# A change to a kernel

A Trainium2 kernel in Tile. Each change is traced through the code before it is run; then its result is given, and at the end why.

## The inputs

From the reference program:

~~~python
D_MODEL = 1024
BATCH = 1
SEQ = 2048
DEPTH = 1
PLE_DIM = 256
D_MIX = D_MODEL
FOX_HEADS = 8
FOX_HEAD_DIM = 64
FOX_WIDTH = FOX_HEADS * FOX_HEAD_DIM
MLSTM_HEADS = 4
MLSTM_HEAD_DIM = 128
MLSTM_WIDTH = MLSTM_HEADS * MLSTM_HEAD_DIM
CONV_WIDTH = 4
D_FF = 4 * D_MODEL
Q_BLOCK = 128
CHUNK = 128
EPS = 1e-6
IN_SIZES = (FOX_WIDTH, FOX_WIDTH, FOX_WIDTH, FOX_HEADS,
            MLSTM_WIDTH, MLSTM_WIDTH, MLSTM_WIDTH, MLSTM_HEADS, MLSTM_HEADS, MLSTM_WIDTH)
IN_COLS = int(sum(IN_SIZES))
IN_SPLITS = tuple(int(s) for s in np.cumsum(IN_SIZES)[:-1])
kernel_name = "hymba_fox_mlstm_sqrelu_ple"
_first_inputs = setup_inputs
~~~

The reference program's inputs, by name, type and shape:

~~~text
x: float32 [1, 2048, 1024]
p: float32 [1, 1, 2048, 256]
w_in: float32 [1, 1024, 3600]
b_fox_f: float32 [1, 8]
b_mlstm_i: float32 [1, 4]
b_mlstm_f: float32 [1, 4]
w_conv: float32 [1, 4, 1024]
g_mix: float32 [1, 1024]
g_fox_out: float32 [1, 512]
g_mlstm_out: float32 [1, 512]
w_out: float32 [1, 1024, 1024]
g_mlp: float32 [1, 1024]
w_up: float32 [1, 1024, 4096]
w_down: float32 [1, 4096, 1024]
w_ple: float32 [1, 256, 1024]
g_ple: float32 [1, 1024]
w_ple_gate: float32 [1, 1024, 1024]
g_final: float32 [1024]
~~~

## The kernel

This version passes the check below.

~~~python
from contextlib import ExitStack
import concourse.bass as bass
import concourse.bass_isa as bass_isa
import concourse.tile as tile
from concourse import mybir
from concourse.masks import make_identity
from concourse._compat import with_exitstack
F32 = mybir.dt.float32
F16 = mybir.dt.float16
BF16 = mybir.dt.bfloat16
I32 = mybir.dt.int32
AF = mybir.ActivationFunctionType
ALU = mybir.AluOpType
AX = mybir.AxisListType
PSUM = bass.MemoryType.PSUM
DRAM = bass.MemoryType.DRAM
P = 128
D = 1024
S = 2048
KT = D // P
NT = S // P
G = 4
GT = S // G
FH = 8
FD = 64
MH = 4
MD = 128
FF = 4096
PD = 256
EPS = 1e-6
YS = 2.0 ** 10
ZB = 4
SB = 3
RC = 2.0
SPB = 4
TOT = 60.0
LK = 3
DM = 8
LAG = 3
PHB = 4
PTB = 3
PD_ = 3
FE = 16.0
FT = 55.0
LN_P = 15 * 0.6931471805599453
FQ, FK, FV, FFG = 0, 512, 1024, 1536
MQ, MK, MV, MI, MF, MO = 1544, 2056, 2568, 3080, 3084, 3088
@with_exitstack
def hybrid_layer(ctx, tc, x, p, w_in, b_fox_f, b_mlstm_i, b_mlstm_f, w_conv, g_mix,
                 g_fox_out, g_mlstm_out, w_out, g_mlp, w_up, w_down, w_ple, g_ple,
                 w_ple_gate, g_final, out):
    nc = tc.nc
    V, A, T, PE, SP = nc.vector, nc.scalar, nc.gpsimd, nc.tensor, nc.sync
    x = x.flatten_outer_dims()
    p = p.rearrange("a b s d -> (a b s) d")
    w_in = w_in.rearrange("a k n -> (a k) n")
    w_out = w_out.rearrange("a k n -> (a k) n")
    w_up = w_up.rearrange("a k n -> (a k) n")
    w_down = w_down.rearrange("a k n -> (a k) n")
    w_ple = w_ple.rearrange("a k n -> (a k) n")
    w_ple_gate = w_ple_gate.rearrange("a k n -> (a k) n")
    out = out.flatten_outer_dims()
    const = ctx.enter_context(tc.tile_pool(name="const", bufs=1))
    small = ctx.enter_context(tc.tile_pool(name="small", bufs=2))
    wst = ctx.enter_context(tc.tile_pool(name="wst", bufs=1))
    whl = ctx.enter_context(tc.tile_pool(name="whl", bufs=2))
    tp = ctx.enter_context(tc.tile_pool(name="tp", bufs=4))
    dr = ctx.enter_context(tc.tile_pool(name="dr", bufs=1, space=DRAM))
    psz = ctx.enter_context(tc.tile_pool(name="psz", bufs=ZB, space=PSUM))
    def phase(name, bufs, space=None):
        kw = dict(space=space) if space is not None else dict(side="right")
        return tc.tile_pool(name=name, bufs=bufs, reuse_waits="tile", **kw)
    ident = const.tile([P, P], F32, name="ident")
    make_identity(nc, ident)
    mneg = const.tile([P, P], F32, name="mneg")
    V.memset(mneg, 0.0)
    T.affine_select(out=mneg, in_=mneg, pattern=[[1, P]], compare_op=ALU.is_ge, fill=-1e30,
                    base=0, channel_multiplier=-1)
    identb = const.tile([P, P], BF16, name="identb")
    V.tensor_copy(identb, ident)
    fneg = const.tile([P, P], BF16, name="fneg")
    V.memset(fneg, 0.0)
    T.affine_select(out=fneg, in_=fneg, pattern=[[-1, P]], compare_op=ALU.is_ge,
                    fill=-(2.0 ** 125), base=0, channel_multiplier=1)
    def rstd_of(v, w, name, c=1.0):
        r = small.tile([P, w], F32, tag="r_r%d" % w, name=name + "_r")
        t = small.tile([P, w], F32, tag="r_t%d" % w, name=name + "_t")
        V.tensor_scalar(t.bitcast(I32), v.bitcast(I32), 1, None, op0=ALU.logical_shift_right)
        V.tensor_scalar(r.bitcast(I32), t.bitcast(I32), -1.0, float(0x5f3759df),
                        op0=ALU.mult, op1=ALU.add)
        for k in (1.0, 1.0, c):
            V.tensor_mul(t, r, r)
            V.scalar_tensor_tensor(t, t, -0.5 * k, v, ALU.mult, ALU.mult)
            V.scalar_tensor_tensor(r, t, 1.5 * k, r, ALU.add, ALU.mult)
        return r
    def pow2_scale(mx, npart, name):
        al = small.tile([P, npart], F32, tag="w_al%d" % npart, name=name + "_al")
        T.partition_all_reduce(al, mx, P, bass_isa.ReduceOp.max)
        V.tensor_scalar_max(al, al, 2.0 ** -30)
        pw = small.tile([P, npart], F32, tag="w_pw%d" % npart, name=name + "_pw", bufs=6)
        V.tensor_scalar(pw.bitcast(I32), al.bitcast(I32), 0x7F800000, None, op0=ALU.bitwise_and)
        sc = small.tile([P, npart], F32, tag="w_sc%d" % npart, name=name + "_sc")
        V.reciprocal(sc, pw)
        V.tensor_scalar_mul(sc, sc, 2.0 ** 14)
        return pw, sc
    def w_load(w, cols, name, pool=None, k0=0, kn=KT):
        st = (pool or wst).tile([P, kn, len(cols), cols[0][1]], F32, tag="st",
                                name=name + "_st", bufs=1)
        for i, (c0, n) in enumerate(cols):
            SP.dma_start(out=st[:, :, i, :],
                         in_=w[k0 * P:(k0 + kn) * P, c0:c0 + n]
                         .rearrange("(k p) n -> p k n", p=P))
        return st
    def prep_w(w, cols, g, name, st=None, k0=0, kn=KT, hl=None):
        npart = len(cols)
        wd = cols[0][1]
        if st is None:
            st = w_load(w, cols, name, None, k0, kn)
        mx = small.tile([P, KT, npart], F32, tag="w_mx%d" % npart, name=name + "_mx")[:, 0:kn]
        V.tensor_reduce(mx, st, axis=AX.X, op=ALU.max, apply_absolute_value=True)
        gb = g[:, k0:k0 + kn].unsqueeze(2).to_broadcast([P, kn, npart])
        V.tensor_mul(mx, mx, gb)
        mp = small.tile([P, npart], F32, tag="w_mp%d" % npart, name=name + "_mp")
        V.tensor_reduce(mp, mx.rearrange("p k n -> p n k"), axis=AX.X, op=ALU.max,
                        apply_absolute_value=True)
        pw, sc = pow2_scale(mp, npart, name)
        gs = small.tile([P, KT, npart], F32, tag="w_gs%d" % npart, name=name + "_gs")[:, 0:kn]
        V.tensor_mul(gs, gb, sc.unsqueeze(1).to_broadcast([P, kn, npart]))
        T.tensor_mul(st, st, gs.unsqueeze(3).to_broadcast([P, kn, npart, wd]))
        big = npart * wd > 16
        if hl is None:
            hl = whl.tile([P, 2, kn, npart * wd], F16, tag="hl" if big else "hlg",
                          name=name + "_hl", bufs=2 if big else 1)
        sf = st.rearrange("p k n w -> p k (n w)")
        A.copy(hl[:, 0], sf)
        V.tensor_sub(hl[:, 1], sf, hl[:, 0])
        return hl, pw
    def prep_rows(w, r0, name, pool):
        st = wst.tile([P, 2, D], F32, tag="st", name=name + "_st", bufs=1)
        SP.dma_start(out=st, in_=w[r0:r0 + 256, :].rearrange("(k p) n -> p k n", p=P))
        mx = small.tile([P, 1], F32, tag="w_mp1", name=name + "_mx")
        V.tensor_reduce(mx, st, axis=AX.XY, op=ALU.max, apply_absolute_value=True)
        pw, sc = pow2_scale(mx, 1, name)
        hl = pool.tile([P, 2, 2, D], F16, tag="hl", name=name + "_hl")
        A.activation(hl[:, 0], st, AF.Copy, scale=sc)
        V.scalar_tensor_tensor(hl[:, 1], st, sc, hl[:, 0], ALU.mult, ALU.subtract)
        return hl, pw
    def scaled(pw, c, name, npart=2):
        r = small.tile([P, npart], F32, tag="inv%d" % npart, name=name, bufs=6)
        V.tensor_scalar_mul(r, pw, c)
        return r
    PASSES = ((0, 0), (0, 1), (1, 0))
    def sumsq(pool, acc, src, name):
        jk = pool.tile([P, GT], F32, tag="r", name=name, bufs=3)
        A.activation(jk[:, 0:src.shape[-1]], src, AF.Square, accum_out=acc)
    def norm_T(pool, yp, g, xs, nm, ss=None):
        yt = tp.tile([P, 2, KT, GT], F16, tag="T", name=f"{nm}t{g}")
        if ss is None:
            ss = small.tile([P, 4, 2], F32, tag="x_ss", name=f"{nm}ss{g}")
            for t in range(4):
                for i in range(2):
                    sumsq(pool, ss[:, t, i:i + 1], xs[t][:, i * GT:(i + 1) * GT],
                          f"{nm}jk{g}_{t}_{i}")
        sv = small.tile([P, 4], F32, tag="x_sv", name=f"{nm}sv{g}")
        V.tensor_add(sv, ss[:, :, 0], ss[:, :, 1])
        V.tensor_scalar(sv, sv, 1.0 / D, EPS, op0=ALU.mult, op1=ALU.add)
        rs = rstd_of(sv, 4, f"{nm}rs{g}", YS)
        for t in range(4):
            if t % 2 == 0:
                y2 = yp.tile([P, 2, 2, D], F16, tag="hl", name=f"{nm}y{g}_{t}")
            yy = y2[:, t % 2]
            A.activation(yy[:, 0], xs[t], AF.Copy, scale=rs[:, t:t + 1])
            V.scalar_tensor_tensor(yy[:, 1], xs[t], rs[:, t:t + 1], yy[:, 0],
                                   ALU.mult, ALU.subtract)
            SP.dma_start_transpose(
                out=yt.rearrange("p a k s -> p (a k) s")[:, :, t * P:(t + 1) * P],
                in_=yy.rearrange("p a d -> p (a d)"))
        return yt[:, 0], yt[:, 1]
    qk_cols = [[(MQ + h * MD, MD), (MK + h * MD, MD)] for h in range(MH)]
    vo_cols = [[(MV + h * MD, MD), (MO + h * MD, MD)] for h in range(MH)]
    yT = []
    sl = ctx.enter_context(phase("sl", 1))
    with phase("p0", 2) as p0:
        xs = []
        def x_load(n):
            for t in range(len(xs), len(xs) + n):
                xt = p0.tile([P, D], F32, tag="x", name=f"x_{t}", bufs=8)
                SP.dma_start(out=xt, in_=x[t * P:(t + 1) * P, :])
                xs.append(xt)
        def x_norm(g):
            yT.append(norm_T(p0, p0, g, xs[4 * g:4 * g + 4], "y"))
        x_load(4)
        grow = p0.tile([64, P], F32, name="grow", bufs=1)
        A.dma_start(out=grow[0:8, :], in_=g_mix.rearrange("a (k p) -> (a k) p", p=P))
        A.dma_start(out=grow[8:12, :], in_=g_fox_out.rearrange("a (k p) -> (a k) p", p=P))
        A.dma_start(out=grow[12:16, :], in_=g_mlstm_out.rearrange("a (k p) -> (a k) p", p=P))
        A.dma_start(out=grow[16:24, :], in_=g_mlp.rearrange("a (k p) -> (a k) p", p=P))
        A.dma_start(out=grow[24:32, :], in_=g_ple.rearrange("a (k p) -> (a k) p", p=P))
        A.dma_start(out=grow[32:64, :], in_=w_conv.rearrange("a j (k p) -> (a j k) p", p=P))
        gps = psz.tile([P, 512], F32, tag="z", name="gps")
        PE.transpose(out=gps[:, 0:64], in_=grow, identity=ident[0:64, 0:64])
        gt = const.tile([P, 64], F32, name="gt")
        V.tensor_copy(gt, gps[:, 0:64])
        g_mix_t, g_out_t, g_mlp_t, g_ple_t = (gt[:, 8 * i:8 * i + 8] for i in range(4))
        wc = gt[:, 32:64].rearrange("p (j k) -> p j k", j=4)
        brow = const.tile([P, 16], F32, name="brow")
        A.dma_start(out=brow[:, 0:8], in_=b_fox_f[0].partition_broadcast(P))
        A.dma_start(out=brow[:, 8:12], in_=b_mlstm_f[0].partition_broadcast(P))
        A.dma_start(out=brow[:, 12:16], in_=b_mlstm_i[0].partition_broadcast(P))
        st_qk = w_load(w_in, qk_cols[0], "wqk0", p0)
        x_load(4)
        st_vo = w_load(w_in, vo_cols[0], "wvo0")
        x_norm(0)
        w_qk0 = prep_w(w_in, qk_cols[0], g_mix_t, "wqk0", st_qk)
        x_load(4)
        x_norm(1)
        w_vo0 = prep_w(w_in, vo_cols[0], g_mix_t, "wvo0", st_vo)
        x_load(4)
        x_norm(2)
        x_norm(3)
    def z_feature(hl, m, g, name):
        ps = psz.tile([P, GT], F32, tag="z", name=name)
        i = 0
        for kt in range(KT):
            for a, b in PASSES:
                PE.matmul(ps, lhsT=hl[:, a, kt, m * P:(m + 1) * P], rhs=yT[g][b][:, kt, :],
                          start=i == 0, stop=i == 3 * KT - 1)
                i += 1
        return ps
    def z_token(hl, t, name, n=256):
        ps = psz.tile([P, GT], F32, tag="z", name=name)
        g, o = t // 4, (t % 4) * P
        i = 0
        for kt in range(KT):
            for a, b in PASSES:
                PE.matmul(ps[:, 0:n], lhsT=yT[g][b][:, kt, o:o + P], rhs=hl[:, a, kt, 0:n],
                          start=i == 0, stop=i == 3 * KT - 1)
                i += 1
        return ps
    crow = dr.tile([P, P], F32, name="crow")
    mrow = dr.tile([64, P], F32, name="mrow")
    mixd = dr.tile([KT, P, 2, S], F16, name="mixd")
    pled = dr.tile([S, D], F32, name="pled")
    wod = dr.tile([S, D], F32, name="wod")
    class Carve:
        def __init__(self, tiles):
            self.tiles, self.at = list(tiles), 0
        def tile(self, shape, dt, name):
            n = 1
            for d in shape[1:]:
                n *= d
            if self.at + n > self.tiles[0].shape[-1]:
                self.tiles.pop(0)
                self.at = 0
            r = self.tiles[0][0:shape[0], self.at:self.at + n]
            self.at += n
            if len(shape) == 3:
                r = r.rearrange("p (a b) -> p a b", a=shape[1])
            return r
    def gates(gp, gpp):
        ones = gp.tile([P, P], F32, name="ones")
        V.memset(ones, 1.0)
        tri = gp.tile([P, P], F32, name="tri")
        T.affine_select(out=tri, in_=ones, pattern=[[1, P]], compare_op=ALU.is_ge, fill=0.0,
                        base=0, channel_multiplier=-1)
        hlg, pwg = prep_w(w_in, [(FFG, 8), (MI, 8)], g_mix_t, "wg")
        invg = scaled(pwg, 2.0 ** -24, "invg")
        gz = gpp.tile([P, NT, 16], F32, tag="m", name="gz")
        for t in range(NT):
            g, o = t // 4, (t % 4) * P
            i = 0
            for kt in range(KT):
                for a, b in PASSES:
                    PE.matmul(gz[:, t, :], lhsT=yT[g][b][:, kt, o:o + P], rhs=hlg[:, a, kt, :],
                              start=i == 0, stop=i == 3 * KT - 1)
                    i += 1
        gl = gp.tile([P, NT, 16], F32, name="gl")
        V.tensor_mul(gl.rearrange("p t (n w) -> p t n w", n=2),
                     gz.rearrange("p t (n w) -> p t n w", n=2),
                     invg.unsqueeze(1).unsqueeze(3).to_broadcast([P, NT, 2, 8]))
        lx = gp.tile([P, NT, 12], F32, name="lx")
        V.tensor_add(lx[:, :, 0:8], gl[:, :, 0:8],
                     brow[:, 0:8].unsqueeze(1).to_broadcast([P, NT, 8]))
        V.tensor_add(lx[:, :, 8:12], gl[:, :, 12:16],
                     brow[:, 8:12].unsqueeze(1).to_broadcast([P, NT, 4]))
        gi = gp.tile([P, NT, 4], F32, name="gi")
        V.tensor_add(gi, gl[:, :, 8:12], brow[:, 12:16].unsqueeze(1).to_broadcast([P, NT, 4]))
        lxf = lx.rearrange("p t n -> p (t n)")
        na = gp.tile([P, NT * 12], F32, name="na")
        V.scalar_tensor_tensor(na, lxf, -1.0, lxf, ALU.mult, ALU.min)
        e0 = gp.tile([P, NT * 12], F32, name="e0")
        A.activation(e0, na, AF.Exp)
        e1 = gp.tile([P, NT * 12], F32, name="e1")
        V.tensor_scalar_max(e1, e0, 4.248354255291589e-18)
        A.activation(e1, e1, AF.Ln)
        V.scalar_tensor_tensor(e1, na, -40.0, e1, ALU.max, ALU.subtract)
        V.scalar_tensor_tensor(e0, e1, 1.0, e0, ALU.add, ALU.mult)
        V.tensor_scalar_add(e1, e0, 2.0)
        V.reciprocal(na, e1)
        V.tensor_mul(e0, e0, na)
        z2 = gp.tile([P, NT * 12], F32, name="z2")
        V.tensor_mul(z2, e0, e0)
        V.tensor_scalar_mul(e1, z2, 1.0 / 15)
        for k in (13, 11, 9, 7, 5, 3):
            V.scalar_tensor_tensor(e1, e1, 1.0 / k, z2, ALU.add, ALU.mult)
        V.scalar_tensor_tensor(e1, e1, 1.0, e0, ALU.add, ALU.mult)
        V.tensor_scalar_min(lxf, lxf, 0.0)
        lf = gp.tile([P, NT * 12], F32, name="lf")
        V.scalar_tensor_tensor(lf, e1, -2.0, lxf, ALU.mult, ALU.add)
        cps = gpp.tile([P, 2, 256], F32, tag="m", name="cps")
        PE.matmul(cps[:, 0, 0:NT * 12], lhsT=tri, rhs=lf, start=True, stop=True)
        PE.matmul(cps[:, 1, 0:NT * 12], lhsT=ones, rhs=lf, start=True, stop=True)
        bl = gp.tile([P, NT, 12], F32, name="bl")
        V.tensor_copy(bl, cps[:, 0, 0:NT * 12].rearrange("p (t n) -> p t n", n=12))
        tot = gp.tile([P, NT, 12], F32, name="tot")
        V.tensor_copy(tot, cps[:, 1, 0:NT * 12].rearrange("p (t n) -> p t n", n=12))
        tf = gp.tile([P, FH, NT], F32, name="tf")
        V.tensor_copy(tf, tot[:, :, 0:8].rearrange("p t n -> p n t"))
        keep = gp.tile([P, FH, NT], F32, name="keep")
        V.memset(keep, 1.0)
        V.memset(keep[:, :, 0:1], 0.0)
        cs = gp.tile([P, FH, NT], F32, name="cs")
        V.tensor_tensor_scan(cs.rearrange("p n t -> p (n t)"), keep.rearrange("p n t -> p (n t)"),
                             tf.rearrange("p n t -> p (n t)"), 0.0, ALU.mult, ALU.add)
        V.tensor_sub(cs, cs, tf)
        cf = gp.tile([P, FH, NT], F32, name="cf")
        V.tensor_add(cf, cs, bl[:, :, 0:8].rearrange("p t n -> p n t"))
        tps = gpp.tile([P, 512], F32, tag="m", name="tps")
        PE.transpose(out=tps[:, 0:P], in_=cf.rearrange("p n t -> p (n t)"), identity=ident)
        crs = gp.tile([P, P], F32, name="crs")
        V.tensor_copy(crs, tps[:, 0:P])
        SP.dma_start(out=crow, in_=crs)
        bm = bl[:, :, 8:12]
        V.tensor_sub(a_s, gi, bm)
        am = gp.tile([P, NT, MH], F32, name="am")
        T.partition_all_reduce(am.rearrange("p t n -> p (t n)"),
                               a_s.rearrange("p t n -> p (t n)"), P, bass_isa.ReduceOp.max)
        mnew = gp.tile([P, NT, MH], F32, name="mnew")
        for h in range(MH):
            V.tensor_tensor_scan(mnew[:, :, h], am[:, :, h], tot[:, :, 8 + h], 0.0,
                                 ALU.max, ALU.add)
        mpv = gp.tile([P, NT, MH], F32, name="mpv")
        V.memset(mpv[:, 0, :], 0.0)
        V.tensor_copy(mpv[:, 1:NT, :], mnew[:, 0:NT - 1, :])
        ml = gp.tile([P, NT, MH], F32, name="ml")
        V.tensor_max(ml, mpv, am)
        tps2 = gpp.tile([P, 512], F32, tag="m", name="tps2")
        PE.transpose(out=tps2[0:64, 0:P], in_=a_s.rearrange("p t n -> p (t n)"), identity=ident)
        PE.transpose(out=tps2[0:64, P:2 * P], in_=mpv.rearrange("p t n -> p (t n)"),
                     identity=ident)
        at = gp.tile([64, P], F32, name="at")
        V.tensor_copy(at, tps2[0:64, 0:P])
        cm = gp.tile([64, P], F32, name="cm")
        V.tensor_tensor_scan(cm, at, at, -1e38, ALU.max, ALU.max)
        V.tensor_max(cm, cm, tps2[0:64, P:2 * P])
        tps3 = gpp.tile([P, 512], F32, tag="m", name="tps3")
        PE.transpose(out=tps3[:, 0:64], in_=cm, identity=ident[0:64, 0:64])
        mt = gp.tile([P, NT, MH], F32, name="mt")
        V.tensor_copy(mt, tps3[:, 0:64].rearrange("p (t n) -> p t n", n=MH))
        V.tensor_scalar_mul(cm, cm, -1.0)
        SP.dma_start(out=mrow, in_=cm)
        V.tensor_sub(w_int, mpv, mt)
        A.activation(w_int, w_int, AF.Exp)
        V.tensor_sub(w_k, a_s, ml)
        A.activation(w_k, w_k, AF.Exp)
        V.tensor_scalar_mul(w_k, w_k, float(MD) ** -0.5)
        V.tensor_sub(dec, mpv, ml)
        A.activation(dec, dec, AF.Exp)
        V.tensor_add(em, bm, mt)
        V.tensor_scalar(em, em, -1.0, 88.0, op0=ALU.mult, op1=ALU.min)
        A.activation(em, em, AF.Exp)
    vog = {}
    def ml_z(h, mq):
        if h == 0:
            (hq, pwq), (hv, pwv) = w_qk0, w_vo0
        else:
            hq, pwq = prep_w(w_in, qk_cols[h], g_mix_t, f"wqk{h}")
            hv, pwv = prep_w(w_in, vo_cols[h], g_mix_t, f"wvo{h}")
        invq = scaled(pwq, 2.0 ** -24, f"invqk{h}")
        invv = scaled(pwv, 2.0 ** -24, f"invvo{h}")
        for k in ((1, 0) if h == 0 else () if h == 1 else (h,)):
            vog[k] = (sl.tile([P, NT, MD + 1], F32, tag=f"va{k % 2}", name=f"va{k}", bufs=1),
                      sl.tile([P, NT, MD], F32, tag=f"og{k % 2}", name=f"og{k}", bufs=1))
        va, og = vog[h]
        V.memset(va[:, :, MD:MD + 1], 1.0)
        us = []
        for m in range(2):
            u = sl.tile([P, S + 3], F32, tag="u", name=f"u{h}_{m}", bufs=2)
            V.memset(u[:, 0:3], 0.0)
            us.append(u)
        def zqk(g):
            for m in range(2):
                ps = z_feature(hq, m, g, f"zqk{h}_{m}_{g}")
                A.activation(us[m][:, 3 + g * GT:3 + (g + 1) * GT], ps, AF.Copy,
                             scale=invq[:, m:m + 1])
        def zvo(g):
            for t in range(4 * g, 4 * g + 4):
                ps = z_token(hv, t, f"zvo{h}_{t}")
                A.activation(va[:, t, 0:MD], ps[:, 0:MD], AF.Copy, scale=invv[:, 0:1])
                V.tensor_scalar(og[:, t, :], ps[:, MD:2 * MD], invv[:, 1:2], None, op0=ALU.mult)
        if h == 0:
            for g in range(G):
                zqk(g)
                zvo(g)
        else:
            for g in range(G):
                zqk(g)
        qk = []
        for m in range(2):
            o = mq.tile([P, S], F32, tag="qk", name=f"qk{h}_{m}", bufs=4)
            u = us[m]
            ci = m * MH + h
            V.tensor_scalar(o, u[:, 0:S], wc[:, 0, ci:ci + 1], None, op0=ALU.mult)
            for j in range(1, 4):
                V.scalar_tensor_tensor(o, u[:, j:j + S], wc[:, j, ci:ci + 1], o,
                                       ALU.mult, ALU.add)
            A.activation(o, o, AF.Silu)
            qk.append(o)
        if h > 0:
            for g in range(G):
                zvo(g)
        return qk, va, og
    with phase("mq", 1) as mq, phase("mbig", 1) as mb, phase("mc", 2) as mc, \
            phase("mps", 8 - ZB, PSUM) as mpp:
        w_int, w_k, dec, em, a_s = (mc.tile([P, NT, MH], F32, name=n, bufs=1)
                                    for n in ("w_int", "w_k", "dec", "em", "a_s"))
        z0 = ml_z(0, mq)
        gates(Carve([mb.tile([P, 2064], F32, tag="num", name="scr0", bufs=1),
                     mb.tile([P, 2048], F32, tag="w", name="scr1", bufs=1)]), mpp)
        for h in range(MH):
            (q, k), va, og = z0 if h == 0 else ml_z(h, mq)
            wt = mb.tile([P, NT, P], F32, tag="w", name=f"wt{h}", bufs=1)
            SP.dma_start(out=wt, in_=mrow.rearrange("(t n) s -> n t s", n=MH)[h]
                         .partition_broadcast(P))
            V.tensor_add(wt, wt, mneg.unsqueeze(1).to_broadcast([P, NT, P]))
            num = mb.tile([P, NT, MD + 1], F32, tag="num", name=f"num{h}", bufs=1)
            cst = None
            ss = mc.tile([P, NT], F32, tag="ss", name=f"mss{h}")
            for c in range(NT):
                cc = slice(c * P, (c + 1) * P)
                A.activation(wt[:, c, :], wt[:, c, :], AF.Exp, bias=a_s[:, c, h:h + 1])
                sps = mpp.tile([P, 512], F32, tag="m", name=f"s{h}_{c}")
                PE.matmul(sps[:, 0:P], lhsT=k[:, cc], rhs=q[:, cc], start=True, stop=True)
                V.scalar_tensor_tensor(wt[:, c, :], sps[:, 0:P], float(MD) ** -0.5, wt[:, c, :],
                                       ALU.mult, ALU.mult)
                nps = mpp.tile([P, 512], F32, tag="m", name=f"n{h}_{c}")
                PE.matmul(nps[:, 0:MD + 1], lhsT=wt[:, c, :], rhs=va[:, c, :], start=True,
                          stop=True)
                if c:
                    ips = mpp.tile([P, 512], F32, tag="m", name=f"i{h}_{c}")
                    PE.matmul(ips[:, 0:MD + 1], lhsT=q[:, cc], rhs=cst, start=True, stop=True)
                    A.activation(num[:, c, :], ips[:, 0:MD + 1], AF.Copy,
                                 scale=w_int[:, c, h:h + 1])
                    V.tensor_add(num[:, c, :], num[:, c, :], nps[:, 0:MD + 1])
                else:
                    V.tensor_copy(num[:, c, :], nps[:, 0:MD + 1])
                jk = mc.tile([P, P], F32, tag="jk", name=f"mjk{h}_{c}")
                A.activation(jk, num[:, c, 0:MD], AF.Square, accum_out=ss[:, c:c + 1])
                if c == NT - 1:
                    continue
                kps = mpp.tile([P, 512], F32, tag="m", name=f"k{h}_{c}")
                PE.transpose(out=kps[:, 0:P], in_=k[:, cc], identity=ident)
                kw = mc.tile([P, P], F32, tag="kw", name=f"kw{h}_{c}")
                A.activation(kw, kps[:, 0:P], AF.Copy, scale=w_k[:, c, h:h + 1])
                cps = mpp.tile([P, 512], F32, tag="m", name=f"c{h}_{c}")
                PE.matmul(cps[:, 0:MD + 1], lhsT=kw, rhs=va[:, c, :], start=True, stop=True)
                cn = mc.tile([P, MD + 1], F32, tag="cst", name=f"cst{h}_{c}")
                if c:
                    V.scalar_tensor_tensor(cn, cst, dec[:, c, h:h + 1], cps[:, 0:MD + 1],
                                           ALU.mult, ALU.add)
                else:
                    V.tensor_copy(cn, cps[:, 0:MD + 1])
                cst = cn
            A.activation(og, og, AF.Sigmoid)
            rd = mc.tile([P, NT], F32, tag="rd", name=f"mrd{h}")
            V.scalar_tensor_tensor(rd, num[:, :, MD], -1.0, num[:, :, MD], ALU.mult, ALU.max)
            V.tensor_max(rd, rd, em[:, :, h])
            V.reciprocal(rd, rd)
            V.tensor_mul(ss, ss, rd)
            V.tensor_mul(ss, ss, rd)
            V.tensor_scalar(ss, ss, 1.0 / MD, EPS, op0=ALU.mult, op1=ALU.add)
            rr = rstd_of(ss, NT, f"mrr{h}", YS)
            V.tensor_mul(rr, rr, rd)
            mh = mb.tile([P, 2, NT, MD], F16, tag="w", name=f"mh{h}", bufs=1)
            for c in range(NT):
                V.scalar_tensor_tensor(num[:, c, 0:MD], num[:, c, 0:MD], rr[:, c:c + 1],
                                       og[:, c, :], ALU.mult, ALU.mult)
            A.copy(mh[:, 0], num[:, :, 0:MD])
            T.tensor_sub(mh[:, 1], num[:, :, 0:MD], mh[:, 0])
            for i in range(2):
                mT = mb.tile([P, S], F16, tag="mT", name=f"mT{h}_{i}", bufs=2)
                SP.dma_start_transpose(out=mT.rearrange("p (t s) -> p t s", s=P),
                                       in_=mh[:, i].rearrange("p t s -> p (t s)"))
                SP.dma_start(out=mixd[4 + h, :, i], in_=mT)
    wple = {}
    def ple_w():
        hl = whl.tile([P, 2, 2, D], F16, tag="hl", name="wple_hl")
        pwp = small.tile([P, 2], F32, tag="wple", name="wple_pw", bufs=1)
        st = fst[0][:, 0:1024].rearrange("p (k n) -> p k n", k=2)
        for i in range(2):
            cs = slice(i * 512, (i + 1) * 512)
            SP.dma_start(out=st, in_=w_ple[:, cs].rearrange("(k p) n -> p k n", p=P))
            mx = small.tile([P, 1], F32, tag="w_mp1", name=f"wple{i}_mx")
            V.tensor_reduce(mx, st, axis=AX.XY, op=ALU.max, apply_absolute_value=True)
            pw, sc = pow2_scale(mx, 1, f"wple{i}")
            V.tensor_copy(pwp[:, i:i + 1], pw)
            A.activation(hl[:, 0, :, cs], st, AF.Copy, scale=sc)
            V.scalar_tensor_tensor(hl[:, 1, :, cs], st, sc, hl[:, 0, :, cs],
                                   ALU.mult, ALU.subtract)
        wple[0] = hl, pwp
    def ple_parts(sp, t0, t1):
        wp, pwp = wple[0]
        def pre(t):
            pin = sp[:, 512 * (t % 2):512 * (t % 2) + 512].bitcast(F32)
            SP.dma_start(out=pin, in_=p[t * P:(t + 1) * P, :])
            pm = small.tile([P, 1], F32, tag="p_pm", name=f"pm{t}", bufs=6)
            V.tensor_reduce(pm, pin, axis=AX.X, op=ALU.max, apply_absolute_value=True)
            V.tensor_scalar_max(pm, pm, 2.0 ** -60)
            V.tensor_scalar(pm.bitcast(I32), pm.bitcast(I32), 0x7F800000, None,
                            op0=ALU.bitwise_and)
            psc = small.tile([P, 1], F32, tag="p_sc", name=f"psc{t}", bufs=6)
            V.reciprocal(psc, pm)
            V.tensor_scalar_mul(psc, psc, 2.0 ** 14)
            pe = small.tile([P, 2], F32, tag="p_pe", name=f"pe{t}", bufs=6)
            V.tensor_scalar(pe, pwp, pm, 2.0 ** -28, op0=ALU.mult, op1=ALU.mult)
            ph = sp[:, 1024:1536].rearrange("p (a d) -> p a d", a=2)
            A.activation(ph[:, 0], pin, AF.Copy, scale=psc)
            V.scalar_tensor_tensor(ph[:, 1], pin, psc, ph[:, 0], ALU.mult, ALU.subtract)
            return ph, pe
        def trans(ph, pe):
            pT = sp[:, 1536:2048].rearrange("p (a k s) -> p a k s", a=2, k=2)
            SP.dma_start_transpose(out=pT.rearrange("p a k s -> p (a k) s"),
                                   in_=ph.rearrange("p a d -> p (a d)"))
            return pT, pe
        def token(pT, pe, t):
            for hf in range(2):
                hs = slice(hf * 512, (hf + 1) * 512)
                ps = psz.tile([P, GT], F32, tag="z", name=f"pp{t}_{hf}")
                i = 0
                for k in range(2):
                    for a, b in PASSES:
                        PE.matmul(ps, lhsT=pT[:, a, k, :], rhs=wp[:, b, k, hs],
                                  start=i == 0, stop=i == 5)
                        i += 1
                e = fst[0][:, 1024 + 512 * hf:1536 + 512 * hf]
                A.activation(e, ps, AF.Copy, scale=pe[:, hf:hf + 1])
                A.dma_start(out=pled[t * P:(t + 1) * P, hs], in_=e)
        cur_ = trans(*pre(t0))
        for t in range(t0, t1):
            nxt_ = pre(t + 1) if t + 1 < t1 else None
            yield 2
            token(*cur_, t)
            if nxt_ is not None:
                cur_ = trans(*nxt_)
    DONE = {3: 3, 4: 0, 7: 2, 8: 1}
    GD = (3, 0, 2, 1)
    TD = tuple(4 * g + i for g in GD for i in (3, 2, 1, 0))
    wo_hl, mg = {}, {}
    def wo_prep(r, b):
        hl, pw = prep_w(w_out, [(b * 512, 512)], g_out_t, f"wo{r}_{b}", k0=4 * r, kn=4)
        wo_hl[r, b] = hl, scaled(pw, 2.0 ** -24, f"invo{r}_{b}", 1)
    def wo_token(ps, r, b, t):
        o = (t % 4) * P
        hl = wo_hl[r, b][0]
        i = 0
        for kt in range(4):
            for wa, ya in PASSES:
                PE.matmul(ps, lhsT=mg[t // 4][ya][:, 4 * r + kt, o:o + P], rhs=hl[:, wa, kt, :],
                          start=i == 0, stop=i == 11)
                i += 1
    def wo_parts(evac):
        for b in range(2):
            for t in TD:
                yield 2
                ps = psz.tile([P, GT], F32, tag="z", name=f"om{b}_{t}")
                wo_token(ps, 1, b, t)
                e = evac()
                A.activation(e, ps, AF.Copy, scale=wo_hl[1, b][1][:, 0:1])
                A.dma_start(out=wod[t * P:(t + 1) * P, b * 512:(b + 1) * 512], in_=e)
            wo_prep(0, b)
    def late_parts():
        spare = sl.tile([P, 4128], F16, tag="va0", name="spare", bufs=1)
        n = [0]
        def evac():
            n[0] = (n[0] + 1) % 4
            return spare[:, 1024 * n[0]:1024 * n[0] + 1024].bitcast(F32)
        wo_prep(1, 0)
        wo_prep(1, 1)
        yield from wo_parts(evac)
    QS = 2.0 ** -20
    NP = FH // 2
    second = []
    vts, plsp, fk, fhl, fst = {}, {}, {}, {}, {}
    lows = []
    def defer(fn):
        lows.append(fn)
        if len(lows) > 2:
            lows.pop(0)()
    def flush():
        while lows:
            lows.pop(0)()
    def second_keys():
        flush()
        for KB, KL, ps, gs in second:
            A.activation(KB[64:128, gs], ps[64:128], AF.Copy, scale=QS)
            V.scalar_tensor_tensor(KL[64:128, gs], ps[64:128], QS, KB[64:128, gs],
                                   ALU.mult, ALU.subtract)
            V.tensor_copy(KB[0:64, gs], KB[64:128, gs])
        second.clear()
    def pair_parts(j, box):
        z = fox_z(j + 1, box)
        pl = ple_parts(plsp[0], *((0, 5), (5, 10), (10, 16))[j])
        for i, n in enumerate(z):
            if i % 3 == 1 and i < 20:
                m = next(pl, None)
                yield n + (m or 0)
            else:
                yield n
    def fox_z(j, box):
        if j == 0:
            fhl[0] = whl.tile([P, 2, 2, KT, P], F16, tag="hl", name="fox_hl")
            fst[0] = wst.tile([P, 2 * D], F32, tag="st", name="fox_st")
        def prep(c0, i, nm):
            cols = [(c0 + j * P, P)]
            st = fst[0][:, 0:D].rearrange("p (k c n) -> p k c n", k=KT, c=1)
            SP.dma_start(out=st[:, :, 0, :],
                         in_=w_in[:, cols[0][0]:cols[0][0] + P].rearrange("(k p) n -> p k n", p=P))
            return prep_w(w_in, cols, g_mix_t, f"{nm}{j}", st=st, hl=fhl[0][:, i])
        hq, pwq = prep(FQ, 0, "wfq")
        hv, pwv = prep(FV, 1, "wfv")
        iv = small.tile([P, 2], F32, tag="iv", name=f"iv{j}")
        V.tensor_scalar_mul(iv[:, 0:1], pwv, 2.0 ** -4)
        V.tensor_mul(iv[:, 1:2], iv[:, 0:1], iv[:, 0:1])
        V.tensor_scalar_mul(iv[:, 1:2], iv[:, 1:2], 1.0 / FD)
        def vtile(k):
            vts[k] = sl.tile([P, NT, 2, 129], F16, tag=f"va{k % 2}", name=f"vt{k}", bufs=1)
        Q = sl.tile([P, 2, S], F16, tag=f"og{j % 2}", name=f"Q{j}", bufs=1)
        if j == 0:
            fk[0] = sl.tile([P, 2, S], F16, tag="u", name="K", bufs=2)
            fk[1] = sl.tile([P, 2, S], F16, tag="u", name="KL", bufs=2)
            T.memset(fk[1][64:128, 0], 0.0)
            T.memset(fk[1][0:64, 1], 0.0)
        K, KLA, KLB = fk[0], fk[1][:, 0], fk[1][:, 1]
        QA, QB, KA, KB = Q[:, 0], Q[:, 1], K[:, 0], K[:, 1]
        vtile(j)
        for g in range(G):
            yield 4
            gs = slice(g * GT, (g + 1) * GT)
            ps = z_feature(hq, 0, g, f"zfq{j}_{g}")
            A.activation(QA[0:64, gs], ps[0:64], AF.Copy, scale=QS)
            A.activation(QB[64:128, gs], ps[64:128], AF.Copy, scale=QS)
            defer(lambda ps=ps, gs=gs: (
                V.scalar_tensor_tensor(QA[64:128, gs], ps[0:64], QS, QA[0:64, gs],
                                       ALU.mult, ALU.subtract),
                V.scalar_tensor_tensor(QB[0:64, gs], ps[64:128], QS, QB[64:128, gs],
                                       ALU.mult, ALU.subtract)))
        hk, pwk = prep(FK, 0, "wfk")
        fs = small.tile([P, 3], F32, tag="fs", name=f"fs{j}")
        V.tensor_mul(fs[:, 0:1], pwq, pwk)
        V.tensor_scalar_mul(fs[:, 0:1], fs[:, 0:1], 2.0 ** -11)
        V.tensor_scalar_mul(fs[:, 1:2], fs[:, 0:1], -1.0)
        V.reciprocal(fs[:, 2:3], fs[:, 1:2])
        vt = vts[j]
        V.memset(vt[:, :, :, 0:1], 1.0)
        for t in range(NT):
            yield 1
            ps = z_token(hv, t, f"zv{j}_{t}", P)
            src = ps[:, 0:P].rearrange("p (h d) -> p h d", h=2)
            A.activation(vt[:, t, :, 1:65], src, AF.Copy, scale=QS)
            defer(lambda t=t, src=src: V.scalar_tensor_tensor(
                vt[:, t, :, 65:129], src, QS, vt[:, t, :, 1:65], ALU.mult, ALU.subtract))
        for g in range(G):
            yield 4
            gs = slice(g * GT, (g + 1) * GT)
            ps = z_feature(hk, 0, g, f"zfk{j}_{g}")
            A.activation(KA[0:64, gs], ps[0:64], AF.Copy, scale=QS)
            defer(lambda ps=ps, gs=gs: (
                V.scalar_tensor_tensor(KLA[0:64, gs], ps[0:64], QS, KA[0:64, gs],
                                       ALU.mult, ALU.subtract),
                V.tensor_copy(KA[64:128, gs], KA[0:64, gs])))
            second.append((KB, KLB, ps, gs))
        box.append((fs, iv, vt, ((QA, KA, KLA), (QB, KB, KLB))))
    cnt = [0]
    ROWS = ((15,),) + tuple((14 - i, i) for i in range(7)) + ((7,),)
    def fox_rows(fl, fpp, h, rows, bias, fs, qkl):
        Qt, Kt, KL = qkl
        tag = f"{h}_{rows[0]}"
        nu = (sum(rows) + len(rows) + 7) // 8
        st = [fl.tile([P, 1024], F32, tag="sp", name=f"sp{tag}_{u}", bufs=SPB)
              for u in range(nu)]
        at = 0
        for r, i in enumerate(rows):
            qs = slice(i * P, (i + 1) * P)
            mx, kb, parts = None, 0, []
            while kb <= i:
                u, o = divmod(at + kb, 8)
                n = min(4, 8 - o, 8 - kb % 8, i + 1 - kb)
                ps = fpp.tile([P, 512], F32, tag="s", name=f"s{tag}_{r}_{kb}", bufs=SB)
                ks = slice(kb * P, (kb + n) * P)
                PE.matmul(ps[:, 0:n * P], lhsT=Qt[:, qs], rhs=Kt[:, ks], start=True, stop=False)
                diag = kb + n > i
                PE.matmul(ps[:, 0:n * P], lhsT=Qt[:, qs], rhs=KL[:, ks], start=False,
                          stop=not diag)
                if diag:
                    PE.matmul(ps[:, (n - 1) * P:n * P], lhsT=identb, rhs=fneg, start=False,
                              stop=True)
                m = fl.tile([P, 1], F32, tag="mx", name=f"mx{tag}_{r}_{kb}", bufs=8)
                V.tensor_tensor_reduce(out=st[u][:, o * P:(o + n) * P], in0=ps[:, 0:n * P],
                                       in1=bias[kb // 8][:, kb % 8 * P:(kb % 8 + n) * P],
                                       scale=1.0, scalar=-3.0e38 if mx is None else mx,
                                       op0=ALU.add, op1=ALU.max, accum_out=m)
                mx = m
                if parts and parts[-1][0] == u:
                    parts[-1][2] = o + n
                else:
                    parts.append([u, o, o + n])
                kb += n
            at += i + 1
            nb = fl.tile([P, 1], F32, tag="nb", name=f"nb{tag}_{r}", bufs=8)
            V.tensor_scalar(nb, mx, fs[:, 1:2], LN_P, op0=ALU.mult, op1=ALU.add)
            for u, o0, o1 in parts:
                sl_ = st[u][:, o0 * P:o1 * P]
                A.activation(sl_, sl_, AF.Exp, bias=nb, scale=fs[:, 0:1])
        pts = []
        for u in range(nu):
            ph = fl.tile([P, 2048], F16, tag="ph", name=f"ph{tag}_{u}", bufs=PHB)
            cnt[0] += 1
            A.copy(ph[:, 0:1024], st[u])
            eng = V if cnt[0] % DM == 3 else T
            eng.tensor_sub(ph[:, 1024:2048], st[u], ph[:, 0:1024])
            pt = fl.tile([P, 16, P], F16, tag="pt", name=f"pt{tag}_{u}", bufs=PTB)
            SP.dma_start_transpose(out=pt, in_=ph)
            pts.append(pt)
        return pts
    def fox_av(fl, fpp, h, rows, pts, vt, ogs):
        if not avt:
            avt.append(fpp.tile([P, 2, 2, P], F32, name="av", bufs=1))
        slot[0] ^= 1
        aps = avt[0][:, slot[0]]
        at = 0
        for r, i in enumerate(rows):
            ar = aps[:, r, 0:65]
            for kb in range(i + 1):
                pt, o = pts[(at + kb) // 8], (at + kb) % 8
                vs = vt[:, kb, (h % 2), :]
                PE.matmul(ar, lhsT=pt[:, o, :], rhs=vs[:, 0:65], start=kb == 0, stop=False)
                PE.matmul(ar[:, 1:65], lhsT=pt[:, o, :], rhs=vs[:, 65:129], start=False,
                          stop=False, skip_group_check=True)
                PE.matmul(ar, lhsT=pt[:, 8 + o, :], rhs=vs[:, 0:65], start=False, stop=kb == i)
            at += i + 1
        for r, i in enumerate(rows):
            V.tensor_copy(ogs[i // 4][:, i % 4, h % 2, :], aps[:, r, 0:65])
    posts, avq, loads, avt, slot = [], [], [], [], [0]
    def drain(n):
        while sum(e[0] for e in avq) > n or (avq and not avq[0][0]):
            e = avq.pop(0)
            if e[0]:
                fox_av(*e[1:])
            else:
                posts.append([PD_, *e[1:]])
    def mix_load(lo, hi):
        for g in GD:
            if lo:
                mt_ = tp.tile([P, 2, KT, GT], F16, tag="T", name=f"mix{g}")
                mg[g] = mt_[:, 0], mt_[:, 1]
            gs = slice(g * GT, (g + 1) * GT)
            for a in range(2):
                SP.dma_start(out=mg[g][a][:, lo:hi, :],
                             in_=mixd[lo:hi, :, a, gs].rearrange("k p s -> p k s"))
                yield
    def late(all_=False):
        for e in posts:
            e[0] -= 1
        while posts and (all_ or posts[0][0] <= 0):
            fox_post(*posts.pop(0)[1:])
    def fox_attn(fl, fpp, j, z, fill):
        fs, iv, vt, qkls = z
        ogs = {}
        for hh in range(2):
            h = 2 * j + hh
            bias = {}
            for sg in (1, 0):
                b = fl.tile([P, 1024], F32, tag="bias", name=f"bias{h}_{sg}", bufs=2)
                SP.dma_start(out=b.rearrange("p (t s) -> p t s", s=P),
                             in_=crow[h * NT + 8 * sg:h * NT + 8 * sg + 8, :]
                             .partition_broadcast(P))
                V.tensor_scalar(b, b, fs[:, 2:3], None, op0=ALU.mult)
                bias[sg] = b
            for k, rows in enumerate(ROWS):
                pts = fox_rows(fl, fpp, h, rows, bias, fs, qkls[hh])
                for i in rows:
                    if hh == 0 and i // 4 not in ogs:
                        ogs[i // 4] = fl.tile([P, 4, 2, FD + 1], F32, tag="og",
                                              name=f"og{j}_{i // 4}", bufs=4)
                fill(sum(rows) + len(rows) + RC)
                avq.append((1, fl, fpp, h, rows, pts, vt, ogs))
                if hh == 1 and k in DONE:
                    g = DONE[k]
                    avq.append((0, fl, j, g, ogs[g], iv))
                drain(LAG)
                late()
                if h == FH - 2 and k == LK:
                    loads.append(mix_load(0, NP - 1))
                if loads:
                    next(loads[0], None)
        if j == NP - 1:
            for _ in loads[0]:
                pass
            for k in range(LAG - 1, -1, -1):
                fill(FE)
                drain(k)
                late()
            fill(1e9)
            late(all_=True)
    def fox_post(fl, j, g, og_, iv):
        of = og_.rearrange("p q h d -> p (q h) d")
        lw, og = of[:, :, 0], of[:, :, 1:FD + 1]
        sq = fl.tile([P, 2048], F16, tag="ph", name=f"psq{j}_{g}", bufs=PHB)
        sq = sq[:, 0:1024].bitcast(F32).rearrange("p (q d) -> p q d", d=FD)
        T.tensor_mul(sq, og, og)
        ss = fl.tile([P, 8], F32, tag="ss", name=f"fss{j}_{g}", bufs=2)
        V.tensor_reduce(ss, sq, axis=AX.X, op=ALU.add)
        el = fl.tile([P, 8], F32, tag="el", name=f"fel{j}_{g}", bufs=2)
        V.scalar_tensor_tensor(el, lw, EPS, lw, ALU.mult, ALU.mult)
        V.scalar_tensor_tensor(ss, ss, iv[:, 1:2], el, ALU.mult, ALU.add)
        rr = rstd_of(ss, 8, f"frr{j}_{g}", YS)
        V.tensor_scalar(rr, rr, iv[:, 0:1], None, op0=ALU.mult)
        V.tensor_mul(og, og, rr.unsqueeze(2).to_broadcast([P, 8, FD]))
        po = fl.tile([P, 2048], F16, tag="ph", name=f"po{j}_{g}", bufs=PHB)
        mh = po[:, 0:1024].rearrange("p (a s) -> p a s", a=2)
        mq = mh.rearrange("p a (q d) -> p a q d", d=FD)
        A.copy(mq[:, 0], og)
        V.tensor_sub(mq[:, 1], og, mq[:, 0])
        if j < NP - 1:
            mT = po[:, 1024:2048].rearrange("p (t s) -> p t s", s=P)
            SP.dma_start_transpose(out=mT, in_=mh.rearrange("p a s -> p (a s)"))
            SP.dma_start(out=mixd[j][:, :, g * GT:(g + 1) * GT],
                         in_=mT.rearrange("p (a t) s -> p a (t s)", a=2))
        else:
            for a in range(2):
                SP.dma_start_transpose(
                    out=mg[g][a][:, j, :].rearrange("p (t s) -> p t s", s=P), in_=mh[:, a])
    box = []
    for _ in fox_z(0, box):
        pass
    second_keys()
    with phase("fl", 2) as fl, phase("fps", 2, PSUM) as fpp:
        def filler(parts, total):
            parts = iter(parts)
            st = [0.0, next(parts, None)]
            def fill(n):
                flush()
                st[0] += n * total / (272.0 + 18 * RC)
                while st[1] is not None and st[0] >= st[1]:
                    st[0] -= st[1]
                    st[1] = next(parts, None)
            return fill
        for j in range(NP):
            nxt = []
            if j < NP - 1:
                if j == 0:
                    plsp[0] = fl.tile([P, S], F16, name="plsp", bufs=1)
                    ple_w()
                fill = filler(pair_parts(j, nxt), TOT)
            else:
                for _ in mix_load(NP, KT):
                    pass
                fill = filler(late_parts(), FT)
            fox_attn(fl, fpp, j, box[0], fill)
            fill(1e9)
            second_keys()
            box = nxt
    xp = ctx.enter_context(phase("xp", 1))
    wh2 = ctx.enter_context(phase("wh2", 3))
    mm = ctx.enter_context(phase("mm", 2))
    mmp = ctx.enter_context(phase("mmps", 8 - ZB, PSUM))
    x1 = {}
    for k, tag in enumerate(("og0", "u", "u", "og1", "va0", "va1", "", "")):
        if tag:
            xx = sl.tile([P, 2, D], F32, tag=tag, name=f"x1_{k}", bufs=2 if tag == "u" else 1)
        else:
            xx = xp.tile([P, 2, D], F32, name=f"x1_{k}")
        for i in range(2):
            t = TD[2 * k + i]
            x1[t] = xx[:, i]
            SP.dma_start(out=x1[t], in_=x[t * P:(t + 1) * P, :])
    def mm_token(ps, aT, t, hl):
        o = (t % 4) * P
        i = 0
        for kt in range(KT):
            for wa, ya in PASSES:
                PE.matmul(ps, lhsT=aT[t // 4][ya][:, kt, o:o + P], rhs=hl[:, wa, kt, :],
                          start=i == 0, stop=i == 3 * KT - 1)
                i += 1
    y1T = {}
    ss1 = mm.tile([P, G, 4, 2], F32, name="ss1", bufs=1)
    ss2 = mm.tile([P, G, 4, 2], F32, name="ss2", bufs=1)
    ss3 = mm.tile([P, NT, 2], F32, name="ss3", bufs=1)
    gw = {}
    def gate_w(b):
        hl = None
        if b > 1:
            hl = wh2.tile([P, 2, KT, 256], F16, tag="hl", name=f"wpg{b}_hl")
        hl, pw = prep_w(w_ple_gate, [(b * 256, 256)], g_ple_t, f"wpg{b}", hl=hl)
        gw[b] = hl, scaled(pw, 2.0 ** -24, f"invg{b}", 1)
    RS = 2.0 ** -28
    y2T = {}
    NB = FF // 256
    def mlp_up(jb, g, wu):
        hid = mm.tile([P, 2, 2, GT], F16, tag="hid", name=f"hid{jb}_{g}")
        for m in range(2):
            ps = psz.tile([P, GT], F32, tag="z", name=f"h{jb}_{g}_{m}")
            i = 0
            for kt in range(KT):
                for a, b in PASSES:
                    PE.matmul(ps, lhsT=wu[:, a, kt, m * P:(m + 1) * P],
                              rhs=y1T[g][b][:, kt, :], start=i == 0, stop=i == 3 * KT - 1)
                    i += 1
            r = mm.tile([P, GT], F32, tag="r", name=f"r{jb}_{g}_{m}", bufs=3)
            A.activation(r, ps, AF.Relu, scale=RS)
            r2 = mm.tile([P, GT], F32, tag="r", name=f"r2{jb}_{g}_{m}", bufs=3)
            V.scalar_tensor_tensor(r2, ps, RS, r, ALU.mult, ALU.mult)
            A.copy(hid[:, 0, m], r2)
            T.tensor_sub(hid[:, 1, m], r2, hid[:, 0, m])
        return hid
    def mlp_down(jb, g, hid, wd, fac):
        for t in range(3, -1, -1):
            for hf in range(2):
                ps = mmp.tile([P, 512], F32, tag="d", name=f"d{jb}_{g}_{t}_{hf}")
                i = 0
                for m in range(2):
                    for a, b in PASSES:
                        PE.matmul(ps, lhsT=hid[:, a, m, t * P:(t + 1) * P],
                                  rhs=wd[:, b, m, hf * 512:(hf + 1) * 512],
                                  start=i == 0, stop=i == 5)
                        i += 1
                xs = x1[4 * g + t][:, hf * 512:(hf + 1) * 512]
                V.scalar_tensor_tensor(xs, ps, fac, xs, ALU.mult, ALU.add)
                if jb == NB - 1:
                    sumsq(mm, ss2[:, g, t, hf:hf + 1], xs, f"y2jk{g}_{t}_{hf}")
        if jb == NB - 1:
            y2T[g] = norm_T(mm, wh2, g, [x1[4 * g + i] for i in range(4)], "y2", ss=ss2[:, g])
    def mlp_w(jb):
        wu, pwu = prep_w(w_up, [(jb * 256, 256)], g_mlp_t, f"wu{jb}")
        wd, pwd = prep_rows(w_down, jb * 256, f"wd{jb}", wh2)
        fac = small.tile([P, 1], F32, tag="fac", name=f"fac{jb}", bufs=3)
        V.tensor_mul(fac, pwu, pwu)
        V.tensor_mul(fac, fac, pwd)
        V.tensor_scalar_mul(fac, fac, 2.0 ** -6)
        return wu, wd, fac
    def mlp_steps():
        pend = None
        for jb in range(NB):
            wu, wd, fac = mlp_w(jb)
            for g in GD:
                hid = mlp_up(jb, g, wu)
                if pend is not None:
                    mlp_down(*pend)
                pend = (jb, g, hid, wd, fac)
                if jb == NB - 1 and g == GD[1]:
                    gate_w(0)
                yield
        gate_w(1)
        mlp_down(*pend)
    mlp = mlp_steps()
    for b in range(2):
        for t in TD:
            ps = mmp.tile([P, 512], F32, tag="d", name=f"o{b}_{t}")
            wo_token(ps, 0, b, t)
            g = t // 4
            xs = x1[t][:, b * 512:(b + 1) * 512]
            V.scalar_tensor_tensor(xs, ps, wo_hl[0, b][1][:, 0:1], xs, ALU.mult, ALU.add)
            if b == 0:
                for c in range(2):
                    cs = slice(c * 512, (c + 1) * 512)
                    e = mm.tile([P, GT], F32, tag="e", name=f"wos{c}_{t}", bufs=5)
                    SP.dma_start(out=e, in_=wod[t * P:(t + 1) * P, cs])
                    (T if c else V).tensor_add(x1[t][:, cs], x1[t][:, cs], e)
            sumsq(mm, ss1[:, g, t % 4, b:b + 1], xs, f"y1jk{b}_{t}")
            if b == 1 and t % 4 == 0:
                y1T[g] = norm_T(mm, wh2, g, [x1[4 * g + i] for i in range(4)], "y1", ss=ss1[:, g])
                if g in GD[2:]:
                    next(mlp)
    for _ in mlp:
        pass
    gfin = mm.tile([P, D], F32, tag="hid", name="gfin")
    SP.dma_start(out=gfin, in_=g_final.partition_broadcast(P))
    def finish(ts):
        t0, n = ts
        fs = small.tile([P, n], F32, tag="f_ss%d" % n, name=f"fss_{t0}")
        V.tensor_reduce(fs, ss3[:, t0:t0 + n], axis=AX.X, op=ALU.add)
        V.tensor_scalar(fs, fs, 1.0 / D, EPS, op0=ALU.mult, op1=ALU.add)
        rs = rstd_of(fs, n, f"frs{t0}")
        for k in range(n - 1, -1, -1):
            y = x1[t0 + k]
            V.scalar_tensor_tensor(y, y, rs[:, k:k + 1], gfin, ALU.mult, ALU.mult)
            SP.dma_start(out=out[(t0 + k) * P:(t0 + k + 1) * P, :], in_=y)
    def gate_mm(c, t, i, ps):
        mm_token(ps[:, i * 256:(i + 1) * 256], y2T, t, gw[2 * c + i][0])
    def gate_end(c, t, ps):
        cs = slice(c * GT, (c + 1) * GT)
        emb = mm.tile([P, GT], F32, tag="e", name=f"emb{c}_{t}", bufs=5)
        SP.dma_start(out=emb, in_=pled[t * P:(t + 1) * P, cs])
        gate = mm.tile([P, GT], F32, tag="e", name=f"gate{c}_{t}", bufs=5)
        for i in range(2):
            h = slice(i * 256, (i + 1) * 256)
            A.activation(gate[:, h], ps[:, h], AF.Sigmoid, scale=gw[2 * c + i][1])
        T.tensor_mul(gate, gate, emb)
        V.tensor_add(x1[t][:, cs], x1[t][:, cs], gate)
        sumsq(mm, ss3[:, t, c:c + 1], x1[t][:, cs], f"fjk{c}_{t}")
    for c in range(2):
        held = {}
        for n, t in enumerate(TD):
            if c == 0 and n < 4:
                if n == 0:
                    for u in TD[:4]:
                        held[u] = mmp.tile([P, 512], F32, tag="d", name=f"pg{c}_{u}")
                        gate_mm(c, u, 0, held[u])
                ps = held[t]
            else:
                ps = mmp.tile([P, 512], F32, tag="d", name=f"pg{c}_{t}")
                gate_mm(c, t, 0, ps)
            gate_mm(c, t, 1, ps)
            gate_end(c, t, ps)
            if c == 0 and n in (1, 6):
                gate_w(2 + (n == 6))
            if c:
                if t == TD[-1] or t == TD[-2]:
                    finish((t, 1))
                elif t % 2 == 0:
                    finish((t, 2))
_INS = ['x', 'p', 'w_in', 'b_fox_f', 'b_mlstm_i', 'b_mlstm_f', 'w_conv', 'g_mix', 'g_fox_out',
        'g_mlstm_out', 'w_out', 'g_mlp', 'w_up', 'w_down', 'w_ple', 'g_ple', 'w_ple_gate',
        'g_final']
_OUTS = [((1, S, D), 'float32')]
def kernel(**inputs):
    import numpy as _np
    import concourse.bacc as _bacc
    from concourse.bass_utils import run_bass_kernel_spmd as _run
    nc = _bacc.Bacc("TRN2", target_bir_lowering=False, num_devices=1)
    arrays, args = {}, []
    for name in _INS:
        a = _np.ascontiguousarray(inputs[name])
        arrays[f"in_{name}_dram"] = a
        args.append(nc.dram_tensor(f"in_{name}_dram", a.shape, mybir.dt.from_np(a.dtype),
                                   kind="ExternalInput").ap())
    for i, (shape, dtype) in enumerate(_OUTS):
        dt = mybir.dt.from_np(_np.dtype(dtype))
        args.append(nc.dram_tensor(f"out_{i}_dram", shape, dt, kind="ExternalOutput").ap())
    with tile.TileContext(nc) as tc:
        hybrid_layer(tc, *args)
    r = _run(nc, [arrays], core_ids=[0])
    return r.results[0]["out_0_dram"]
~~~

## The check

Each version is built for the chip and then run in the instruction-level simulator with its race detector on. The run must end, and the outputs must be finite and agree with the reference within bounds. A version can fail by a data race, a semaphore race, a deadlock, NaN or inf, wrong values, a read of memory that it has not written, or a refusal by the build. The simulator fills memory that was never written with NaN and refuses most reads of bytes that still belong to an earlier tile. Tile gives a tile its slot at its first write; tiles of one tag take their slots in the order in which the code first writes them, while other ready work may be reordered; a deadlock over slots is found when the kernel is built.

## Change 1, to the kernel above

~~~diff
--- before.py
+++ after.py
@@ -1047,7 +1047,7 @@
     for i, (shape, dtype) in enumerate(_OUTS):
         dt = mybir.dt.from_np(_np.dtype(dtype))
         args.append(nc.dram_tensor(f"out_{i}_dram", shape, dt, kind="ExternalOutput").ap())
-    with tile.TileContext(nc) as tc:
+    with tile.TileContext(nc, linearize=True) as tc:
         hybrid_layer(tc, *args)
     r = _run(nc, [arrays], core_ids=[0])
     return r.results[0]["out_0_dram"]
~~~

### Trace

1. The diff has one hunk, in `kernel()`: `tile.TileContext(nc)` becomes `tile.TileContext(nc, linearize=True)`. No tile, tag, shape, index, bank or operand is edited. What it touches is the scheduling of everything traced by `hybrid_layer`: by its name, instructions are kept in the order in which the code traces them. The option's implementation is not printed.

2. What must hold under such an order? A tile takes its slot at its first write, and the slot is free only once every accessor of the earlier tile has run. With reordering, a blocked first write can be passed by ready work. With a line, fewer than bufs earlier tiles of a tag may still have an accessor traced at or after the first write of a new tile. The rotating tags are tested for that.

3. Phase `p0`, tag `x`, bufs=8: x_0..x_7 load, `x_norm(0)` reads x_0..x_3, then x_8..x_11 load; `x_norm(1)` precedes x_12..x_15. The order is sound. Tag `hl` in `p0`: each `y2` is read by its two transposes before the tile two later is written. Sound.

4. Tag `T` in `tp`, bufs=4: four yT tiles, then `mix{g}` written by `mix_load(NP, KT)` at j=3. The last readers of yT are in `fox_z(3)`, finished by `fill(1e9)` at j=2. Then y1T[3] is written after t=12 of b=1, the last reader of mg[3]. y2T[g] comes after `mlp_up(15, g)`. Sound.

5. mLSTM: `va{k % 2}` and `og{k % 2}`, bufs=1: va2 is first written in `ml_z(2)`, traced after head 0's loop. `u` (2 slots) and `qk` (4 slots) are also rewritten only after their readers. Sound.

6. The fox part carries work across pairs through `avq` and `posts`. Which tiles do these entries hold? `avq.append((0, fl, j, g, ogs[g], iv))` holds `iv`, and the `(1, ...)` entries hold `vt` and `pts`. `drain(LAG)` stops when the sum of e[0] is at most 3 and no post entry is at the head of `avq`.

7. State at the end of `fox_attn` for j=0: hh=1, k=8 appends a row entry and a post entry (DONE[8]=1); k=7 did so too (DONE[7]=2). After `drain(3)` the row entries k=6, 7, 8 remain, with the post entries of g=2 behind k=7 and g=1 behind k=8. Only `if j == NP - 1` empties the queue. `fill(1e9)` runs the filler and `second_keys()` flushes lows; neither calls `fox_post`. So at least two calls of `fox_post(fl, 0, g, og_, iv0)` are traced during j=1.

8. When is `iv2` first written? `iv = small.tile([P, 2], F32, tag="iv", name=f"iv{j}")` gives no bufs, and pool `small` has bufs=2. iv0 is written by `fox_z(0, box)`, iv1 by `pair_parts(0, ...)`, which runs `fox_z(1)`. For j=1, `filler(pair_parts(1, nxt), TOT)` evaluates `next(parts, None)` in `st = [0.0, next(parts, None)]`, which runs `fox_z(2)` to its first `yield 4`. Before that yield stand `prep(FQ, 0, ...)`, `prep(FV, 1, ...)` and `V.tensor_scalar_mul(iv[:, 0:1], pwv, 2.0 ** -4)`. So iv2 is written before `fox_attn(j=1)` begins.

9. Does iv2 need iv0's slot? Two slots, third tile of the tag: yes. iv0's remaining readers are `V.scalar_tensor_tensor(ss, ss, iv[:, 1:2], el, ...)` and `V.tensor_scalar(rr, rr, iv[:, 0:1], ...)` in the two pending posts, traced later. Under free scheduling these posts need nothing from iv2, so they can pass and release iv0. Under a fixed order iv2's write waits for iv0's release, the release waits for the posts, and the posts stand behind iv2's write. That is a cycle.

10. A similar place, briefly: vt2 shares va0 (bufs=1) with vt0, which the queued `fox_av` entries read. Its memset comes after four yields of 4, while a first fill grants about 18·60/308 = 3.5, so draining comes sooner. It adds no fault.

11. Values, operands and space are unchanged. The forecast is a slot deadlock on tag `iv` at pair j=1, certain if trace order is binding and found while the kernel is built. The residual doubt is the unprinted meaning of the option.

Verdict before the run: it deadlocks (chance of passing: 7 in 100).

### Result

The version deadlocked.

~~~text
DeadlockException: Deadlock detected!
Tile pt0_14_1_6034 (needed by I-6035, InstDmaTransposeAnt from kernel.py::732) is waiting for a slot of tag 'pt' of pool 'fl' (bufs=3); all of that tag's slots are held by pt0_14_0_6029, pt0_15_0_5982, pt0_15_1_5987.
If the tiles on a line above must be live at the same time, raise bufs= for their tag or give some of them another tag.
  line 1050, in kernel: with tile.TileContext(nc, linearize=True) as tc:
~~~

## Trying a fix

In tag `pt` of `fl`, pt0_15_0, pt0_15_1 and pt0_14_0 hold all three slots; pt0_14_1 waits for a fourth. `fox_rows` makes two tiles for (15,) and two for (14, 0). `drain(LAG)` with LAG=3 traces the first `fox_av` only after a fourth group: eight tiles live in trace order, against PTB=3. `linearize=True` likely binds that order, so the waiting transpose cannot be passed. A repair must trace the readers before the slots run out: LAG=1 still leaves four live, LAG=0 two. Step 9's `iv` cycle would come next: even with LAG=0, PD_=3 carries the posts of g=2 and g=1 past the write of iv2. PD_=1 runs each post in the same `late()`. Shortening both lags needs no space, whereas PTB=8 adds 20 KiB per partition.

~~~diff
--- before.py
+++ after.py
@@ -37,8 +37,8 @@
 LK = 3
 DM = 8
-LAG = 3
+LAG = 0
 PHB = 4
 PTB = 3
-PD_ = 3
+PD_ = 1
 FE = 16.0
 FT = 55.0
~~~

Each group's `fox_av` now follows its own transposes, so at most two `pt` tiles are live, and `avq` and `posts` are empty when a pair ends. That also frees iv0, vt0 and the `og` slots in time. Deferred reads keep at most four `z` tiles; `hl`, `T`, `hid` and `d` also recount within their bufs. The filler keeps its points between rows. The final FE fills vanish, but `fill(1e9)` covers them. A missed later slot cycle remains the main risk. Chance of passing: 86 in 100.

The patched version passed the check.

The run confirms that trace order with LAG=0 and PD_=1 builds and passes the simulator; the patched version was not run on a chip. The patch cures the fault and keeps `linearize=True`. It gives up the lag between a group's transposes and its `fox_av`, and that of the posts. The two constants were changed together, so the run does not prove PD_=1 needed, nor the predicted `iv` cycle. No other place needs mending.

## Why change 1 failed

The deciding rule is Tile's: a tile takes its slot at its first write, and a blocked write can be passed only by work that the order allows ahead of it. Before the change, the `fox_av` matmuls of the first group, which need nothing from the waiting tile, could be ordered ahead of its transpose and release their slots. Under the option they stand behind it.

On a chip. The build stops while the instructions are being ordered, so no program exists and nothing reaches a chip.

The trace in hindsight. Step 9 decided the outcome by the right mechanism, a first write that stands in trace order before its slot's readers, but at a later place than the reported one.

Step 2 is false in "The rotating tags are tested for that": `pt` was not tested, though step 6 names `pts`. Step 11 is false in "slot deadlock on tag `iv` at pair j=1": the message reports tag `pt` at the second row group of head 0, in j=0.

Step 9 is false in "in the two pending posts": the post of g=0, behind k=4, enters `posts` at k=7 and still has a count of 1 after k=8, so three posts are pending at the end of j=0. The `iv` cycle stands in trace order all the same, but no run reached it; the patched version empties both queues before iv2 is written. The first result bears out that trace order is binding.

To carry over. When an option forces trace order on a kernel whose consumers are queued and traced late, check for each rotating tag that at the first write of every tile fewer than `bufs` earlier tiles still have an access traced at or after it. A queued access counts where it is traced, not where it is queued.
